# A change to a kernel

A Trainium2 kernel in Tile. Each change is traced through the code before it is run; then its result is given, and at the end why.

## The inputs

From the reference program:

~~~python
D_MODEL = 1024
BATCH = 1
SEQ = 256
DEPTH = 2
N_MEM = 256
HEAD_DIM = 64
ROT_DIM = HEAD_DIM // 4
ROPE_THETA = 500000.0
EPS = 1e-6
NEG_INF = -1e30
N_MIXERS = 3
A_HEADS = D_MODEL // HEAD_DIM
A_WIDTH = A_HEADS * HEAD_DIM
A_PATTERNS = ((128, 1), (512, 4), (2048, 16))
A_BLOCK = 64
B_HEADS = D_MODEL // (2 * HEAD_DIM)
B_WIDTH = B_HEADS * 2 * HEAD_DIM
B_QBLOCK = 128
C_HEADS = D_MODEL // HEAD_DIM
C_KV_HEADS = max(1, C_HEADS // 8)
C_GROUP = C_HEADS // C_KV_HEADS
C_Q_WIDTH = C_HEADS * HEAD_DIM
C_KV_WIDTH = C_KV_HEADS * HEAD_DIM
C_RADIUS = 128
C_BLOCK = 128
X_HEADS = 4
X_HEAD_DIM = D_MODEL // X_HEADS
_FF_RAW = -(-8 * D_MODEL // 3)
D_FF = -(-_FF_RAW // 256) * 256
N_A = len(range(0, DEPTH, N_MIXERS))
N_B = len(range(1, DEPTH, N_MIXERS))
N_C = len(range(2, DEPTH, N_MIXERS))
N_META = 16
DN_HEADS = 4
DN_DK = 128
DN_DV = 128
DN_KEY = DN_HEADS * DN_DK
DN_VAL = DN_HEADS * DN_DV
CONV_W = 4
CHUNK = 64
SA_HEADS = 8
SA_DH = 64
SA_W = SA_HEADS * SA_DH
def setup_inputs(seed=0):
    out = dict(first_inputs(seed))
    for name, value in second_inputs(seed + 1).items():
        if name != "x":
            out[name + "_2"] = value
    return out
def setup_inputs(seed=0):
    import zlib
    import numpy as np
    out = dict(_drawn_inputs(seed))
    spreads = {}
    factors = {'b_lam_q1': 5.668, 'dn_norm_g_2': 6.242, 'b_grp_2': 8.0, 'b_rtr_2': 4.083}
    for name, (base, spread) in spreads.items():
        noise = np.random.default_rng([zlib.crc32(name.encode()), seed]).standard_normal(out[name].shape)
        drawn = base * np.exp(spread * noise) if base else spread * noise
        out[name] = __import__('jax').numpy.asarray(drawn.astype(out[name].dtype))
    for name, factor in factors.items():
        out[name] = (out[name] * factor).astype(out[name].dtype)
    return out
~~~

## The kernel

This version passes the check below. Parts that the changes do not touch are left out, as marked.

~~~python
import contextlib
import itertools
import math
import numpy as np
import concourse.bass as bass
from concourse import mybir
F32 = mybir.dt.float32
F32R = mybir.dt.float32r
BF16 = mybir.dt.bfloat16
I32 = mybir.dt.int32
AF = mybir.ActivationFunctionType
ALU = mybir.AluOpType
AX = mybir.AxisListType
PSUM = bass.MemoryType.PSUM
D = 1024
S = 256
# ... lines 17 to 22 left out
def bcast_dram(ap, parts=128):
# ... lines 24 to 42 left out
        self.tc, self.nc, self.I = tc, nc, I
# ... lines 44 to 53 left out
    def turn(self, out, x, ident):
        self.nc.tensor.transpose(out, x, ident)
# ... lines 56 to 58 left out
    def copy(self, out, in_, scale=None):
# ... lines 60 to 74 left out
            x = self.act.tile([128, 2 * n, 512], F32R, name="hi" + tag, tag=tag)
            out += [x[:, 2 * i:2 * i + 2, :] for i in range(n)]
        return out
    def split(self, src, shape, g=None, hi=None):
# ... lines 79 to 81 left out
        lo = self.spl.tile(shape, F32R, name="wlo", tag="wlo")
# ... lines 83 to 96 left out
    def parts(self, w, c0, n, g=None, held=()):
        his = self.held(held if HELD else ())
        wv = w.rearrange("(k p) f -> p k f", p=128)
        got = {}
        def part(q):
            if q not in got:
                b = slice(2 * q, 2 * q + 2)
                raw = self.raw.tile([128, 2, n], F32, name="raw", tag="raw")
                self.nc.sync.dma_start(raw, wv[:, b, c0:c0 + n])
                got[q] = self.split(raw, [128, 2, n], None if g is None else g[:, b], his[q] if his else None)
            return got[q]
        return part
    def quarter(self, part, q, KB, ps, xh, xl):
        hi, lo = part(q)
# ... lines 111 to 115 left out
        part = self.parts(w, c0, n, g)
# ... lines 117 to 127 left out
        parts = [self.parts(w, c0, n, g, () if i else held) for i, c0 in enumerate(cs)]
# ... lines 129 to 150 left out
        nc.scalar.activation(junk, x, AF.Square, accum_out=ss)
# ... lines 152 to 154 left out
        hi = self.xp.tile([128, 8, 128], F32R, name="xTh", tag="xTh")
        lo = self.xp.tile([128, 8, 128], F32R, name="xTl", tag="xTl")
# ... lines 157 to 179 left out
        g = self.scr.tile([128, D], F32, name="gb", tag="gb", bufs=1)
# ... lines 181 to 188 left out
        nc.scalar.activation(junk, y, AF.Square, accum_out=st["ss"][:, half:half + 1])
# ... lines 190 to 200 left out
        st = [{}, {}]
# ... lines 202 to 223 left out
    nc, I = c.nc, c.I
    pos_i = c.cst.tile([128, 2], I32, name="pos_i")
    pos = c.cst.tile([128, 2], F32, name="pos")
# ... lines 227 to 260 left out
    tmp = c.cst.tile([128, 2, 8], F32, name="rtmp")
# ... lines 262 to 270 left out
    sh = [128, 8, 8]
# ... lines 272 to 306 left out
    st = {}
# ... lines 308 to 342 left out
    def turn(u, st):
        pt = c.pa.tile([128, 4, 128], F32, name="psP", tag="a")
        for i in range(2):
            for kt in range(2):
                c.turn(pt[:, 2 * i + kt, :], st["P"][:, i, kt * 128:(kt + 1) * 128], c.ident)
        st["PT"] = c.scr.tile([128, 4, 128], F32, name="PT", tag="PT", bufs=3)
        c.copy(st["PT"], pt)
# ... lines 350 to 373 left out
    nc, I = c.nc, c.I
    lam_init = 0.8 - 0.6 * math.exp(-0.3 * 1)
    lv = c.act.tile([128, 4, 64], F32, name="lv", tag="o0")
    for i, nm in enumerate(("b_lam_q1", "b_lam_k1", "b_lam_q2", "b_lam_k2")):
# ... lines 378 to 418 left out
    def turn(u, st):
        pt = c.pa.tile([128, 4, 128], F32, name="psP", tag="a")
        for i in range(2):
            for kt in range(2):
                c.turn(pt[:, 2 * i + kt, :], st["P"][:, i, kt * 128:(kt + 1) * 128], c.ident)
        st["PT"] = c.scr.tile([128, 4, 128], F32, name="PT", tag="PT", bufs=3)
        c.copy(st["PT"], pt)
# ... lines 426 to 450 left out
    nc, I = c.nc, c.I
# ... lines 452 to 476 left out
def cross(c, i, kv, gpost):
    nc, I = c.nc, c.I
# ... lines 479 to 482 left out
        tmp = c.scr.tile([128, 512], F32, name="qtmp", tag="qtmp", bufs=2)
        c.copy(tmp, ps, scale=r16[t])
# ... lines 485 to 488 left out
    def scores(u, st):
        t, hp = u
        P = st["P"] = c.scr.tile([128, 2, S], F32, name="P", tag="P", bufs=3)
# ... lines 492 to 499 left out
        nc.vector.tensor_reduce(m, ps, axis=AX.X, op=ALU.max, negate=True)
# ... lines 501 to 503 left out
    def turn(u, st):
        pt = c.pa.tile([128, 4, 128], F32, name="psP", tag="a")
        for j in range(2):
            for kt in range(2):
                c.turn(pt[:, 2 * j + kt, :], st["P"][:, j, kt * 128:(kt + 1) * 128], c.ident)
        st["PT"] = c.scr.tile([128, 4, 128], F32, name="PT", tag="PT", bufs=3)
        c.copy(st["PT"], pt)
# ... lines 511 to 525 left out
def ffn(c, i, gpost):
    nc, I = c.nc, c.I
# ... lines 528 to 532 left out
    NJ = DFF // 256
    post = [{}, {}]
    def down(js, hTs):
        ws = []
        for j in js:
            ws.append([])
            for half in range(2):
                raw = c.raw.tile([128, 2, 512], F32, name="raw", tag="raw")
                nc.sync.dma_start(raw, wd[:, 2 * j:2 * j + 2, half * 512:(half + 1) * 512])
                ws[-1].append(c.split(raw, [128, 2, 512]))
        last = js[-1] == NJ - 1
        order = [(half, t) for half in range(2) for t in range(2)]
        if last:
            order = [(half, t) for t in range(2) for half in range(2)]
        for half, t in order:
            for j, w, hT in zip(js, ws, hTs):
                for b in range(2):
                    c.mm3(ys[t][half], hT[0][:, b, t * 128:(t + 1) * 128], hT[1][:, b, t * 128:(t + 1) * 128],
                          w[half][0][:, b, :], w[half][1][:, b, :], j == 0 and b == 0, j == NJ - 1 and b == 1)
            if last:
                with c.tc.high_priority(PRIO):
                    c.post_half(ys[t][half], gpost, post[t], half)
                    if half:
                        c.post_end(t, post[t])
    def quarters(j, held=()):
        his = c.held(held if HELD else ())
        got = {}
        def part(q):
            if q not in got:
                b = slice(2 * q, 2 * q + 2)
                raw = c.raw.tile([128, 2, 512], F32, name="raw", tag="raw")
                nc.sync.dma_start(raw[:, :, 0:256], wgu[:, b, j * 256:(j + 1) * 256])
                nc.sync.dma_start(raw[:, :, 256:512], wgu[:, b, DFF + j * 256:DFF + (j + 1) * 256])
                got[q] = c.split(raw, [128, 2, 512], gin[:, b], his[q] if his else None)
            return got[q]
        return part
    def up(j, gu, part, q, t):
        c.quarter(part, q, 8, gu[t], *xT[t])
    def act(gu):
        hh = c.scr.tile([128, 2, 256], F32, name="hh", tag="P", bufs=3)
        for t in range(2):
            sg = c.scr.tile([128, 256], F32, name="sg", tag="sg", bufs=2)
            nc.scalar.activation(sg, gu[t][:, 0:256], AF.Silu, scale=rs[t])
            nc.vector.scalar_tensor_tensor(hh[:, t, :], gu[t][:, 256:512], rs[t], sg, op0=ALU.mult, op1=ALU.mult)
        pt = c.pa.tile([128, 2, S], F32, name="psh", tag="a")
        for t in range(2):
            for b in range(2):
                c.turn(pt[:, b, t * 128:(t + 1) * 128], hh[:, t, b * 128:(b + 1) * 128], c.ident)
        hTh = c.scr.tile([128, 2, S], F32R, name="hTh", tag="PT", bufs=3)
        hTl = c.scr.tile([128, 2, S], F32R, name="hTl", tag="hTl", bufs=2)
        nc.scalar.copy(hTh, pt)
        nc.vector.tensor_sub(hTl, pt, hTh.bitcast(F32))
        return hTh, hTl
    hTs = {}
    first = [[None, None] for _ in range(2)]
    parts = [quarters(0, ("qT", "kT")), quarters(1, ("mkT", "mv0", "mv1"))]
    for t, q in staggered(8):
        j, q = q // 4, q % 4
        if q == 0:
            first[j][t] = c.pa.tile([128, 512], F32, name="psgu", tag="a")
# ... lines 593 to 596 left out
    for j in range(2, NJ):
        gu = [c.pa.tile([128, 512], F32, name="psgu", tag="a") for _ in range(2)]
        part = quarters(j)
# ... lines 600 to 606 left out
def block1(c, dump=None):
    tc, nc, I = c.tc, c.nc, c.I
    with (
        tc.tile_pool(name="xp", bufs=4) as xp,
        tc.tile_pool(name="scr", bufs=2) as scr, tc.tile_pool(name="pa", bufs=4, space=PSUM) as pa,
        tc.tile_pool(name="py", bufs=4, space=PSUM) as py, tc.tile_pool(name="c1", bufs=1) as cst,
    ):
        c.xp, c.scr, c.pa, c.py, c.cst = xp, scr, pa, py, cst
# ... lines 615 to 620 left out
        for n, nm in enumerate(("mem_pre_g", "mem_kv_g", "ffn_pre_g")):
# ... lines 622 to 650 left out
def consts():
    i = np.arange(S)
    d = np.abs(i[:, None] - i[None, :])
    cnt = (d <= 64).astype(np.int32) + ((d % 4 == 0) & (d <= 256)) + ((d % 16 == 0) & (d <= 1024))
    lnc = np.where(cnt > 0, np.log(np.maximum(cnt, 1)), NEG).astype(np.float32)
    inv = (np.float32(500000.0) ** (-np.arange(0, 16, 2, dtype=np.float32) / 16)).astype(np.float32)
    return {"k_lnc": lnc, "k_invf": np.tile(inv, (128, 1)).astype(np.float32), "k_ident": np.eye(128, dtype=np.float32)}
NM = 16
W = S + NM
# ... lines 660 to 666 left out
def consts2(extra=None):
    p = np.arange(128)[:, None]
    j, i64 = p % 64, np.arange(64)[None, :]
    parts = {}
# ... lines 671 to 692 left out
class Area:
# ... lines 694 to 702 left out
    def at(self, o, shape):
        n = int(np.prod(shape[1:]))
        a, t = next((a, t) for a, b, t in self.t if a <= o < b)
        x = t[0:shape[0], o - a:o - a + n]
        return x if len(shape) == 2 else x.rearrange("p (a b) -> p a b", b=shape[2])
    def get(self, tag, shape):
        o, size, n = self.PLACES[tag]
        i = self.n.get(tag, 0)
# ... lines 711 to 717 stand in the diff
        self.G = 4 * len(tiles)
        self.parts = bases[-1] + n
        self.t0, self.t1 = tiles[0], tiles[-1] + 1
    def groups(self):
        for ti, t in enumerate(self.tiles):
# ... lines 723 to 728 left out
class Mixer2:
    def __init__(self, c, l, last):
        self.c, self.l, self.last = c, l, last
        self.k = c.k
        self.have = set()
        self.tiles = [0, 1] if last else [0, 1, 2]
# ... lines 735 to 738 left out
        while not all(n in self.have for n in names):
            yield WAIT
    def plan(self):
        out = [("small", 0, self.ev_small)]
        where = {"k": (512, self.ev_conv), "q": (0, self.ev_conv), "v": (1024, self.ev_conv),
                 "iq": (3592, self.ev_rope), "sq": (2056, self.ev_rope), "sk": (2568, self.ev_rope),
                 "sv": (3080, self.ev_copy), "z": (1536, self.ev_copy)}
        for nm in ORDER:
# ... lines 747 to 749 left out
    def wsplit(self, src):
        c, nc = self.c, self.c.nc
        hi = c.spl.tile([128, 8, 128], F32R, name="whi", tag="whi")
        lo = c.spl.tile([128, 8, 128], F32R, name="wlo", tag="wlo")
# ... lines 754 to 775 left out
    def projections(self):
# ... lines 777 to 783 left out
        for i, (nm, c0, ev) in enumerate(plan):
            split(i)
            hi, lo = splits.pop(i)
# ... lines 787 to 812 left out
        nc.scalar.activation(o, ps, AF.Copy, scale=cw[:, 36 + blk:37 + blk])
# ... lines 814 to 832 left out
        nc.scalar.activation(x, ps, AF.Copy, scale=1.0 if nm == "sk" else 0.125)
# ... lines 834 to 852 left out
        self.gates = c.gates[:, :, self.l, :]
# ... lines 854 to 884 left out
        for B in (BX, BM):
# ... lines 886 to 888 left out
                nc.tensor.matmul(pg[b:b + n, 0, B.t0:B.t1, :], k("U")[b:b + n, 0:n], g, start=True, stop=True)
# ... lines 890 to 893 left out
        for B in (BX, BM):
# ... lines 895 to 909 left out
        for B in (BX, BM):
# ... lines 911 to 932 left out
    def mat(self, B, tag="mat"):
        c, sh = self.c, [B.parts, B.G, B.n]
        if B is BX:
            return c.ar.get(tag + "64", sh)
        return c.mat.tile(sh, F32, name=tag + "16", tag=tag, bufs=8 if tag == "mat" else 1)
# ... lines 938 to 964 left out
        n, G, P = B.n, B.G, B.parts
        gv = lambda v: v[0:P, B.t0:B.t1, :].rearrange("p t h -> p (t h)")[:, :, None].to_broadcast([P, G, n])
        I64 = k("I64")[0:P, None, 0:n].to_broadcast([P, G, n])
# ... lines 968 to 980 left out
        n, G, P = B.n, B.G, B.parts
        FL = yield from self.factors(B, pool)
        bc = lambda m: m[0:P, None, 0:n].to_broadcast([P, G, n])
# ... lines 984 to 989 left out
        TT, T = self.mat(B), self.mat(B)
        nc.vector.tensor_mul(TT, LT, bc(k("L1")))
        nc.vector.tensor_sub(TT, bc(k("I64")), TT)
# ... lines 993 to 1000 left out
            nc.tensor.matmul(pt[b:b + n, g, :], TT[b:b + n, g, :], k("I64")[b:b + n, 0:n],
                             start=True, stop=True, skip_group_check=True)
# ... lines 1003 to 1034 left out
        n, G, P = B.n, B.G, B.parts
# ... lines 1036 to 1045 left out
        n, G = B.n, B.G
# ... lines 1047 to 1069 left out
        sc = c.sm.tile([128, 2, 3, 4], F32, name="ksc", tag="ksc")
# ... lines 1071 to 1184 left out
            on = c.tmp.tile([128, 4, 128], F32, name="on", tag="t2")
# ... lines 1186 to 1227 left out
    def index(self, t):
        c, nc, k = self.c, self.c.nc, self.k
        nk = NM + 128 * (t + 1)
        c0 = COL[t][0]
        acc = c.ar.get("acc", [128, W])
        for b in range(4):
            pss = [c.pB.tile([128, W], F32, name="psi", tag="a") for _ in range(2)]
            for j in range(2):
                nc.tensor.matmul(pss[j][:, 0:nk], self.iqT[64 * j:64 * j + 64, b, c0:c0 + 128],
                                 self.ikT[64 * j:64 * j + 64, 0:nk], start=True, stop=True)
            for j in range(2):
                h = 2 * b + j
                r = c.ar.get("rel", [128, W])
                nc.scalar.activation(r[:, 0:nk], pss[j][:, 0:nk], AF.Relu)
                if h == 0:
                    nc.vector.tensor_scalar(acc[:, 0:nk], r[:, 0:nk], self.iw[:, t, 0:1], None, op0=ALU.mult)
                else:
                    nc.vector.scalar_tensor_tensor(acc[:, 0:nk], r[:, 0:nk], self.iw[:, t, h:h + 1], acc[:, 0:nk],
                                                   op0=ALU.mult, op1=ALU.add)
            yield
        nc.vector.tensor_add(acc[:, nk - 128:nk], acc[:, nk - 128:nk], k("caus"))
        m8 = c.sm.tile([128, 8], F32, name="m8", tag="m8", bufs=2)
        for i in range(8):
            nc.vector.max(m8, acc[:, 0:nk])
            nc.vector.match_replace(out=acc[:, 0:nk], in_to_replace=m8, in_values=acc[:, 0:nk], imm_value=-3e38)
            if i % 2:
                yield
        nc.vector.tensor_scalar(acc[:, 0:nk], acc[:, 0:nk], -2e38, NEG, op0=ALU.is_gt, op1=ALU.mult)
        nc.vector.tensor_add(acc[:, nk - 128:nk], acc[:, nk - 128:nk], k("caus"))
        return acc
# ... lines 1258 to 1261 left out
        mx = c.sm.tile([128, 8], F32, name="dmx", tag="dmx", bufs=2)
# ... lines 1263 to 1322 left out
    def attend_meta(self):
        c, nc, k = self.c, self.c.nc, self.k
        sh = [NM, 4, NM]
        den = c.sm.tile([128, 8], F32, name="dden", tag="dden", bufs=2)
        mx = c.sm.tile([128, 8], F32, name="dmx", tag="dmx", bufs=2)
        Pm = c.tmp.tile([128, 8, NM], F32, name="Pm", tag="Pm", bufs=2)
        hv = lambda x, j: x[0:NM].rearrange("p (b j) -> p j b", j=2)[:, j, :]
        for j in range(2):
# ... lines 1331 to 1334 left out
            P = Pm[0:NM].rearrange("p (b j) k -> p j b k", j=2)[:, j]
# ... lines 1336 to 1345 left out
    def transposed(self):
# ... lines 1347 to 1350 left out
        for t in (0, 1, 2) if self.l else (0, 2, 1):
# ... lines 1352 to 1355 left out
            for k0 in ((0,) if t == 2 else (0, 4)):
# ... lines 1357 to 1361 left out
                hi, lo = (x[:, k0:k0 + kn, c0:c0 + n] for x in c.xT)
                nc.scalar.copy(hi, ps)
                nc.vector.tensor_sub(lo, ps, hi.bitcast(F32))
    def transposed_side(self):
# ... lines 1366 to 1374 left out
        hi, lo = (x[:, :, 0:NM] for x in c.xT)
# ... lines 1376 to 1422 left out
    def w_mms(self, ps, t, kb0, hi, lo):
        c0, n = COL[t]
        for j in range(2):
            kb = kb0 + j
            self.c.mm3(ps[0:n], self.mixT[0][:, kb, c0:c0 + n], self.mixT[1][:, kb, c0:c0 + n], hi[:, j, :], lo[:, j, :],
                       kb == 4, kb == 3)
    def w_first(self):
# ... lines 1430 to 1432 left out
        for half in range(2):
            yield from self.need("kv")
            parts = self.w_slab(half, 1)
# ... lines 1436 to 1443 left out
    def out(self):
# ... lines 1445 to 1447 left out
        hT = [c.big.tile([128, 4, W], F32, name="zT"), c.big.tile([128, 3, 512], F32, name="vb")]
        hT[1] = hT[1].rearrange("p t e -> p (t e)")[:, 0:4 * W].rearrange("p (k w) -> p k w", w=W)
        c.ahead(False)
        order, pl = [2, 0, 1] if 2 in self.tiles else [0, 1], {}
        for half in range(2):
            parts = slabs[half]
            ws = {}
# ... lines 1455 to 1476 left out
        self.c, self.st, self.small = c, {}, small
    def rows(self, which, l, g, b):
        nc, I = self.c.nc, self.c.I
# ... lines 1480 to 1498 left out
        self.c.nc.scalar.activation(h, h, AF.Identity, scale=r[0:n, 1:2], bias=r[0:n, 2:3])
# ... lines 1500 to 1513 left out
        st = self.st[2] = self.small.tile([128, 2, 6], F32, name="lst", tag="lst", bufs=3)
# ... lines 1515 to 1528 left out
def setup2(c, per):
# ... lines 1530 to 1534 left out
    c.ones = per.tile([128, 128], F32, name="ones")
    nc.vector.memset(c.ones, 1.0)
    c.ar = Area(per)
def setup2_rows(c, per):
# ... lines 1539 to 1541 left out
    c.gates = per.tile([128, 2, 2, 4], F32, name="gates")
    for l in range(2):
        nc.sync.dma_start(c.crow[49 * l:49 * l + 48, :], c.I["conv_w_2"][l].rearrange("w (b p) -> (w b) p", p=128))
        nc.sync.dma_start(c.crow[49 * l + 48:49 * l + 49, :], c.I["dn_norm_g_2"][l:l + 1, :])
# ... lines 1546 to 1581 stand in the diff
        m = c.ms.tile([128, N], F32, name=name + "m")
        nc.vector.tensor_reduce(m, x, axis=AX.X, op=ALU.max)
        t = c.ms.tile(sh, F32, name=name + "t")
        io = self.k("ior")[:, None, 0:n].to_broadcast(sh)
        nc.vector.tensor_tensor(t, x, m[:, :, None].to_broadcast(sh), op=ALU.is_equal)
        nc.vector.tensor_mul(t, t, io)
        i = c.ms.tile([128, N], F32, name=name + "i")
        nc.vector.tensor_reduce(i, t, axis=AX.X, op=ALU.min)
# ... lines 1590 to 1612 left out
    def logits(self, hT, t, half, ps, r=None):
# ... lines 1614 to 1616 left out
        for kb in range(4):
# ... lines 1618 to 1626 left out
    def route(self):
        c, nc, k, N, l, I = self.c, self.c.nc, self.k, self.N, self.l, self.c.I
        ms = c.ms
        self.hh = c.mx.tile([128, N, D], F32R, name="hhi", tag="hhi", bufs=1)
        self.hl = c.mx.tile([128, 2, D], F32R, name="hlo", tag="hlo", bufs=1)
        order = [2, 0, 1] if N == 3 else [0, 1]
# ... lines 1633 to 1658 left out
        gp = ms.tile([128, N], F32, name="gp")
        nc.vector.tensor_reduce(gp, t4, axis=AX.X, op=ALU.add)
        nc.vector.reciprocal(gp, gp)
        if N == 3:
            nc.vector.tensor_scalar(og[:, 2, :], og[:, 2, :], k("v16"), None, op0=ALU.mult)
# ... lines 1664 to 1684 left out
        pc = c.pY.tile([32, 1], F32, name="psn", tag="y")
        for t in range(N):
            nc.tensor.matmul(pc, Mf[:, t, :], c.ones16[:, 0:1], start=t == 0, stop=t == N - 1)
        key0 = ms.tile([128, N, 4], F32, name="key0")
# ... lines 1689 to 1692 left out
        self.key0 = key0
        self.ogb, self.pc, self.pp = ogb, pc, pp
# ... lines 1695 to 1697 left out
        g12 = self.g12 = ms.tile([128, 2, N], F32, name="g12")
        nc.vector.tensor_scalar(g12[:, 0], ex, 1.0, None, op0=ALU.add)
        nc.vector.reciprocal(g12[:, 0], g12[:, 0])
        nc.vector.tensor_mul(g12[:, 0], g12[:, 0], gp)
        nc.vector.tensor_mul(g12[:, 1], g12[:, 0], ex)
        if N == 3:
            nc.vector.tensor_scalar(g12[:, :, 2], g12[:, :, 2], k("v16"), None, op0=ALU.mult)
# ... lines 1705 to 1741 stand in the diff
        Gg = ms.tile([128, 1, N, 8], F32, name="Gg")
        nc.vector.tensor_reduce(Gg[:, 0], G.rearrange("p n g e -> p n e g"), axis=AX.X, op=ALU.add)
        v2 = ms.tile([128, 2, N, 8], F32, name="v2")
        nc.vector.tensor_mul(v2, self.o12, Gg.to_broadcast([128, 2, N, 8]))
        v = ms.tile([128, 2, N], F32, name="v")
        nc.vector.tensor_reduce(v, v2, axis=AX.X, op=ALU.add)
        if N == 3:
            nc.vector.tensor_scalar(v[:, :, 2], v[:, :, 2], k("out16"), None, op0=ALU.add)
            nc.vector.tensor_copy(v[64:64 + NM, :, 2], v[0:NM, :, 2])
        sh = [128, 2, N, NB]
        a = ms.tile(sh, F32, name="a")
        w = ms.tile(sh, F32, name="w")
        nc.vector.tensor_sub(a, v[:, :, :, None].to_broadcast(sh), k("io64b")[:, None, None, :].to_broadcast(sh))
        nc.vector.scalar_tensor_tensor(w, a, -OFF, a, op0=ALU.mult, op1=ALU.max)
        self.key = ms.tile([128, N, NB], F32, name="key")
        nc.vector.tensor_tensor(self.key, w[:, 0], w[:, 1], op=ALU.min)
        nc.vector.scalar_tensor_tensor(a, w, 63.5, self.g12[:, :, :, None].to_broadcast(sh), op0=ALU.is_lt, op1=ALU.mult)
        nc.vector.tensor_add(a[:, 0], a[:, 0], a[:, 1])
# ... lines 1760 to 1774 stand in the diff
            nc.sync.dma_start(r[:, :, 0:256], w("w1_2")[:, 4 * i:4 * i + 4, :])
# ... lines 1776 to 1801 stand in the diff
        terms = [(h, t) for t in range(2) for h in (self.hh, self.hl)] + ([(self.hh, 2)] if N == 3 else [])
        for u in us:
            ps = c.pX.tile([128, 2, n], F32, name="psxg", tag="x")
            for j in range(2):
                kb = 2 * u + j
                for i, (h, t) in enumerate(terms):
                    nc.tensor.matmul(ps[:, j, :], h[:, t, kb * 128:(kb + 1) * 128], Og[:, t, :],
# ... lines 1809 to 1811 left out
            nc.vector.tensor_scalar(xg[:, 2 * u + 1, :], ps[:, 1, :], g[:, 2 * u + 1:2 * u + 2], b[:, 2 * u + 1:2 * u + 2],
                                    op0=ALU.mult, op1=ALU.add)
    def back(self, Og, n, Os):
        c, nc, N = self.c, self.c.nc, self.N
        ps = c.pX.tile([128, self.no], F32, name="psO", tag="x")
        for t in range(N):
            m = 128 if t < 2 else 96
            c.turn(ps[0:n, 128 * t:128 * t + m], Og[0:m, t, :].bitcast(F32), c.ident[0:m, 0:m])
# ... lines 1820 to 1825 stand in the diff
        for u in us:
# ... lines 1827 to 1833 stand in the diff
        gu = st.pop("gu")
        gu = gu.rearrange("p (i a b) -> p i a b", i=2, b=128)
        sg = c.mx.tile([128, 2, 128], F32, name="sgm", tag="sgm")
        hm = st["hm"] = c.mx.tile([128, 2, 128], F32, name="hm", tag="hm") if hm is None else hm
        nc.scalar.activation(sg[0:n], gu[0:n, 0], AF.Silu)
        nc.vector.scalar_tensor_tensor(hm[0:n], gu[0:n, 1], gs[0:n], sg[0:n], op0=ALU.mult, op1=ALU.mult)
    def turn(self, st, n, hT=None):
        c, nc = self.c, self.c.nc
        pt = c.pX.tile([128, 2, 128], F32, name="psht", tag="x")
        hm = st.pop("hm")
        for b in range(2):
            c.turn(pt[:, b, 0:n], hm[0:n, b, :], c.ident[0:n, 0:n])
        st["hT"] = c.mx.tile([128, 2, 128], F32, name="hmT", tag="hmT") if hT is None else hT
# ... lines 1847 to 1858 stand in the diff
            yl = c.mx.tile([128, 512], F32R, name="yl", tag="yl")
# ... lines 1860 to 1866 stand in the diff
        for half, (yh, yl) in enumerate(ys):
            pool, tag = (c.pG, "g") if ln and half else (c.pS, "s")
            for t in range(2):
                ps = pool.tile([128, 512], F32, name="pssc", tag=tag)
                nc.tensor.matmul(ps, Os[0:n, 128 * t:128 * t + 128], yh[0:n], start=True, stop=False)
                nc.tensor.matmul(ps, Os[0:n, 128 * t:128 * t + 128], yl[0:n], start=False, stop=True)
                hs = c.hs[t][:, half * 512:half * 512 + 512]
                nc.vector.tensor_add(hs, hs, ps)
                if ln:
                    ln.stats(t, half)
        rs = [ln.factors(t) for t in range(2)] if ln else None
        if self.N == 3:
            ps = (c.pY if ln else c.pS).tile([64, 512], F32, name="pssm", tag="y" if ln else "s")
            for i in range(2):
                for half in range(2):
                    nc.tensor.matmul(ps, Os[0:n, 256 + 32 * half:320 + 32 * half], ys[half][i][0:n],
                                     start=(i, half) == (0, 0), stop=(i, half) == (1, 1))
            nc.vector.tensor_add(self.meta, self.meta, ps)
            if ln:
                ln.side(self.meta)
        if ln:
            for t in range(2):
                ln.finish(t, rs[t])
# ... lines 1890 to 1916 stand in the diff
        self.parts = self.parts + [c.mx.tile([128, 2048], F32, name="wx%d" % i, bufs=1) for i in range(self.n - 12)]
        many = lambda n, shape, dt, nm: [c.mx.tile(shape, dt, name=nm + str(i), tag=nm + str(i), bufs=1) for i in range(n)]
        self.xg = many(2, [128, 8, 256], F32, "xg")
        self.Og = many(2, [128, N, 256], F32R, "Og")
        self.no = 256 if N == 2 else 352
        self.Os = many(4, [128, self.no], F32R, "Os")
        if N == 3:
            self.meta = c.hs[2][0:64, 0:512]
# ... lines 1925 to 1971 stand in the diff
    c.router = []
# ... lines 1973 to 1982 left out
    with nc.allow_non_contiguous_dma(reason="gains as columns"):
        for l in range(2):
            for i, nm in enumerate(("ln1_g_2", "ln1_b_2")):
                nc.sync.dma_start(c.lncol[:, l, i, :], I[nm][l].rearrange("(k p) -> p k", p=128))
        c.ln2col = per.tile([128, 2, 8], F32, name="ln2col")
        for i, nm in enumerate(("ln2_g_2", "ln2_b_2")):
            nc.sync.dma_start(c.ln2col[:, i, :], I[nm][0].rearrange("(k p) -> p k", p=128))
# ... lines 1990 to 1996 stand in the diff
    pool = lambda nm, bufs, **k: c.tc.tile_pool(name=nm, bufs=bufs, reuse_waits="tile", **k)
    with (
        pool("mx", 2) as c.mx, pool("ms", 1) as c.ms,
        pool("pX", 2, space=PSUM) as c.pX, pool("pG", 2, space=PSUM) as c.pG,
        pool("pY", 2, space=PSUM) as c.pY, pool("pS", 2, space=PSUM) as c.pS,
    ):
        with c.tc.manual_schedule(engines={mybir.EngineType.SP}) if SPM else contextlib.nullcontext():
# ... lines 2004 to 2010 left out
def body(tc, I, out):
    nc = tc.nc
    c = Ctx(tc, nc, I)
    with tc.tile_pool(name="per", bufs=1) as per:
# ... lines 2015 to 2019 left out
        with (
            tc.tile_pool(name="act", bufs=1) as c.act, tc.tile_pool(name="raw", bufs=RAWS) as raw,
            tc.tile_pool(name="spl", bufs=HIS) as spl, tc.tile_pool(name="small", bufs=3) as small,
# ... lines 2023 to 2025 left out
        with tc.tile_pool(name="per2", bufs=1, reuse_waits="tile") as per2:
# ... lines 2027 to 2051 left out
    arrays, I = {}, {}
    for name, a in given.items():
        arrays[f"in_{name}_dram"] = a
        I[name] = nc.dram_tensor(f"in_{name}_dram", a.shape, mybir.dt.from_np(a.dtype), kind="ExternalInput").ap()
# ... lines 2056 to 2060 left out
~~~

## The check

Each version is built for the chip and then run in the instruction-level simulator with its race detector on. The run must end, and the outputs must be finite and agree with the reference within bounds. A version can fail by a data race, a semaphore race, a deadlock, NaN or inf, wrong values, a read of memory that it has not written, or a refusal by the build. The simulator fills memory that was never written with NaN and refuses most reads of bytes that still belong to an earlier tile. Tile gives a tile its slot at its first write; tiles of one tag take their slots in the order in which the code first writes them, while other ready work may be reordered; a deadlock over slots is found when the kernel is built.

## Change 1, to the kernel above

~~~diff
--- before.py
+++ after.py
@@ -711,7 +711,7 @@
         self.n[tag] = i + 1
         return self.at(o + size * (i % n), shape)
     def parts(self):
-        return [self.at(2048 * i, [128, 2048]) for i in range(12)]
+        return [self.at(2048 * i, [128, 2048]) for i in (6, 7, 8, 0, 1, 2, 3, 4, 5, 9, 10, 11)]
 class Blk:
     def __init__(self, bases, n, tiles, levels):
         self.bases, self.n, self.tiles, self.levels = bases, n, tiles, levels
@@ -1546,36 +1546,47 @@
     nc.sync.dma_start(c.gates[:, 0], bcast_dram(c.I["a_log_2"]))
     nc.sync.dma_start(c.gates[:, 1], bcast_dram(c.I["dt_bias_2"]))
 NE, DE = 32, 256
-NP = NE // 2
-NB = NE + 8
-FIRST = (0, 8, 16, 24, 4, 12, 20, 28)
+FIRST = (0, 8, 16, 24, 12)
 NF = len(FIRST)
-OFF = 1000.0
+BIG = 3
+SMALL = 24
+FREE = BIG + SMALL
+GROUPS = [2] * ((NF + BIG) // 2) + [4] * (SMALL // 4)
+START = [sum(GROUPS[:g]) for g in range(len(GROUPS) + 1)]
+NG = len(GROUPS)
+MAIN = START[NG]
+OVER = 20
+NB = MAIN + OVER
+OFF = 100000.0
 SPM = 1
 def consts3():
     p = np.arange(128)[:, None]
     q = np.arange(128)[None, :]
     row = lambda x: np.tile(np.asarray(x), (128, 1))
     first = np.isin(np.arange(NE), FIRST)
-    return {"Us128": p < q, "io64": row(np.arange(64)), "ior": row(np.arange(8) - 100), "v16": p < NM,
-            "out16": 1e5 * (p >= NM), "io64b": row(64 * np.arange(NB)), "iob": row(np.arange(NB)),
-            "st0": row(64 * (NF - first)), "g64": row(64 * np.argsort(FIRST)),
-            "few": np.where(p < NE, np.where(first[p % NE], 1e9, 0.5), 0), "own": q[:, 0:4] // 2 == p // 64}
-def part_places(n):
-    of = lambda p, i: [(p, i, b) for b in range(2)] if 0 <= p < NP else []
-    freed = [x for p in range(NP + 1) for x in of(p, 0) + of(p, 1) + of(p - 1, 2)]
-    out = {}
-    for k, x in enumerate(x for p in range(NP) for i in range(3) for x in of(p, i)):
-        out[x] = k if k < n else out[freed[k - n]]
-    rest = [k for k in range(n) if k not in (out[NP - 1, 2, 0], out[NP - 1, 2, 1])]
-    out.update({(NP, i, b): rest[2 * i + b] for i in range(3) for b in range(2)})
+    num = np.array([FIRST.index(e) if e in FIRST else 0 for e in range(NE)])
+    b = np.arange(NB)
+    big = np.where((b >= NF) & (b < NF + BIG), b - NF, np.where(b >= MAIN, b - MAIN + BIG, -1000))
+    return {"io64": row(np.arange(64)), "ior": row(np.arange(8) - 100), "v16": p < NM,
+            "out16": 1e5 * (p >= NM), "io64b": row(64 * b), "iob1": row(b + 1), "big": row(big), "iop": p,
+            "st64": np.where(p < NE, 64 * first[p % NE], 0), "r64": row(64 * first), "rnum": row(64 * num),
+            "rfree": row(64 * NF - 64 * first), "own2": q[:, 0:4] // 2 == p // 64, "own4": q[:, 0:8] // 2 == p // 32}
+def part_order():
+    out = []
+    for g, n in enumerate(GROUPS):
+        x = [(g, i, b) for i in range(3) for b in range(n)]
+        out += sorted(x, key=lambda x: x[2] + START[g] >= NF) if START[g] < NF else x
     return out
+PARTS = part_order()
+LATE = 2
 class Moe:
     def __init__(self, c, l, tiles):
         self.c, self.l, self.tiles, self.N = c, l, tiles, len(tiles)
         self.k = c.k
         self.n = 14 if l == 0 else 15
-        self.order = part_places(self.n)
+        self.at = {x: k % self.n for k, x in enumerate(PARTS)}
+        last = [self.at[x] for x in PARTS if x[0] == NG - 1]
+        self.spare = [k for k in range(self.n) if k not in last]
     def onehot(self, x, n, name, oh=None):
         c, nc, N = self.c, self.c.nc, self.N
         sh = [128, N, n]
@@ -1705,37 +1716,69 @@
     def blocks(self):
         c, nc, k, N = self.c, self.c.nc, self.k, self.N
         ms = c.ms
+        col = lambda nm: ms.tile([32, 1], F32, name=nm)
+        row = lambda nm: ms.tile([128, 32], F32, name=nm)
         pos = ms.tile([128, N, 32], F32, name="pos")
         nc.vector.tensor_copy(pos, self.pp)
-        first = lambda x: x.rearrange("p n (g e) -> p n g e", e=4)[:, :, :, 0]
-        cnt = ms.tile([32, 1], F32, name="cnt")
-        nx = ms.tile([32, 1], F32, name="nx")
-        nc.vector.tensor_copy(cnt, self.pc)
-        nc.vector.tensor_scalar(nx, cnt, k("few")[0:32], None, op0=ALU.is_gt)
-        for j in (1, 2, 3, 4):
-            nc.vector.scalar_tensor_tensor(nx, cnt, 64.0 * j + 0.5, nx, op0=ALU.is_gt, op1=ALU.add)
-        px = c.pX.tile([128, 33], F32, name="psx", tag="x")
-        nc.tensor.matmul(px[:, 0:32], nx.to_broadcast([32, 128]), k("Us")[0:32, 0:32], start=True, stop=True)
-        nc.tensor.matmul(px[0:32, 32:33], k("U")[0:32, 0:32], nx, start=True, stop=True)
-        S = ms.tile([128, 32], F32, name="S")
-        nc.vector.scalar_tensor_tensor(S, px[:, 0:32], 64.0, k("st0"), op0=ALU.mult, op1=ALU.add)
-        inc = ms.tile([32, 1], F32, name="inc")
-        nc.vector.tensor_scalar(inc, px[0:32, 32:33], float(NF), None, op0=ALU.add)
+        r, t = col("r"), col("t")
+        bs = ms.tile([32, 2], F32, name="bs")
+        nc.vector.tensor_scalar(r, self.pc, k("st64")[0:32], 0.0, op0=ALU.subtract, op1=ALU.max)
+        nc.vector.tensor_scalar(bs[:, 0:1], r, 32.5, None, op0=ALU.is_gt)
+        for j in (2, 3, 4):
+            nc.vector.scalar_tensor_tensor(bs[:, 0:1], r, 64.0 * j - 31.5, bs[:, 0:1], op0=ALU.is_gt, op1=ALU.add)
+        nc.vector.scalar_tensor_tensor(t, bs[:, 0:1], -64.0, r, op0=ALU.mult, op1=ALU.add)
+        nc.vector.tensor_scalar(bs[:, 1:2], t, 0.5, None, op0=ALU.is_gt)
+        px = c.pX.tile([128, 97], F32, name="psx", tag="x")
+        for i, (j, m) in enumerate(((0, k("Us")[0:32, 0:32]), (0, k("I64")[0:32, 0:32]), (1, k("Us")[0:32, 0:32]),
+                                    (0, c.ones[0:32, 0:1]))):
+            n = m.shape[1]
+            nc.tensor.matmul(px[:, 32 * i:32 * i + n], bs[:, j:j + 1].to_broadcast([32, 128]), m, start=True, stop=True)
+        nb = ms.tile([128, 2], F32, name="nb")
+        nc.vector.tensor_scalar(nb[:, 0:1], px[:, 96:97], float(BIG), None, op0=ALU.min)
+        nc.vector.tensor_scalar(nb[:, 1:2], px[:, 96:97], -float(BIG), 0.0, op0=ALU.add, op1=ALU.max)
+        LB, L, o, sB = row("LB"), row("L"), row("o"), row("sB")
+        nc.vector.tensor_copy(LB, px[:, 0:32])
+        nc.vector.tensor_copy(L, px[:, 32:64])
+        nc.vector.tensor_scalar(sB, px[:, 64:96], nb[:, 0:1], None, op0=ALU.add)
+        nc.vector.tensor_scalar(o, sB, FREE - 0.5, nb[:, 1:2], op0=ALU.is_ge, op1=ALU.mult)
+        nc.vector.tensor_add(sB, sB, o)
+        lo, hi, sc = col("lo"), col("hi"), col("sc")
+        j32 = ms.tile([32, 32], F32, name="j32")
+        for src, dst in ((LB, lo), (sB, sc)):
+            nc.vector.tensor_tensor_reduce(out=j32, in0=src[0:32], in1=k("I64")[0:32, 0:32], scale=1.0, scalar=0.0,
+                                           op0=ALU.mult, op1=ALU.add, accum_out=dst)
+        nc.vector.tensor_add(hi, lo, bs[:, 0:1])
+        nc.vector.scalar_tensor_tensor(sc, sc, NF + 1.0, bs[:, 1:2], op0=ALU.add, op1=ALU.mult)
         le = ms.tile([32, NB + 1], F32, name="le")
-        nc.vector.tensor_scalar(le[:, 0:NB], k("iob")[0:32], inc, None, op0=ALU.is_ge)
-        nc.vector.tensor_copy(le[:, NB:NB + 1], nx)
-        G = ms.tile([128, N, 32], F32, name="G")
-        nc.vector.tensor_add(G, pos, S[:, None, :].to_broadcast([128, N, 32]))
-        d = ms.tile([128, 1, NF], F32, name="d8")
-        nc.vector.tensor_sub(d, k("g64")[:, None, :], first(S[:, None, :]))
-        m = ms.tile([128, N, NF], F32, name="m8")
-        nc.vector.scalar_tensor_tensor(m, first(pos), 63.5, d.to_broadcast([128, N, NF]), op0=ALU.is_lt, op1=ALU.mult)
-        nc.vector.tensor_add(first(G), first(G), m)
+        e = le[:, 0:NB]
+        nc.vector.tensor_scalar(e, k("big")[0:32], lo, None, op0=ALU.is_ge)
+        nc.vector.scalar_tensor_tensor(e, k("big")[0:32], hi, e, op0=ALU.is_lt, op1=ALU.mult)
+        nc.vector.scalar_tensor_tensor(e, k("iob1")[0:32], sc, e, op0=ALU.is_equal, op1=ALU.add)
+        nc.vector.tensor_reduce(le[:, NB:NB + 1], le[:, MAIN:NB], axis=AX.X, op=ALU.add)
         pe = c.pX.tile([1, NB + 1], F32, name="pse", tag="x")
-        nc.tensor.matmul(pe, c.ones[0:32, 0:1], le, start=True, stop=True)
+        nc.tensor.matmul(pe[:, 0:NB], k("iop")[0:32], le[:, 0:NB], start=True, stop=True)
+        nc.tensor.matmul(pe[:, NB:NB + 1], c.ones[0:32, 0:1], le[:, NB:NB + 1], start=True, stop=True)
         self.ii = ms.tile([1, NB + 1], I32, name="ii")
-        nc.vector.tensor_scalar(self.ii[:, 0:NB], pe[:, 0:NB], NE - 1.0, None, op0=ALU.min)
-        nc.vector.tensor_scalar(self.ii[:, NB:NB + 1], pe[:, NB:NB + 1], float(NF), None, op0=ALU.add)
+        nc.vector.tensor_copy(self.ii, pe)
+        T = row("T")
+        nc.vector.scalar_tensor_tensor(T, L, 64.0, k("r64"), op0=ALU.mult, op1=ALU.add)
+        nc.vector.tensor_sub(sB, sB, L)
+        nc.vector.scalar_tensor_tensor(sB, sB, 64.0, k("rfree"), op0=ALU.mult, op1=ALU.add)
+        nc.vector.scalar_tensor_tensor(LB, LB, 64.0, k("rfree"), op0=ALU.mult, op1=ALU.add)
+        bc = lambda x: x[:, None, :].to_broadcast([128, N, 32])
+        G, m = (ms.tile([128, N, 32], F32, name=nm) for nm in "Gm")
+        nc.vector.tensor_add(G, pos, bc(LB))
+        nc.vector.tensor_scalar(G, G, 64.0 * (NF + BIG) - 0.5, 64.0 * (MAIN - NF - BIG), op0=ALU.is_ge, op1=ALU.mult)
+        nc.vector.tensor_sub(LB, LB, sB)
+        nc.vector.tensor_add(G, G, bc(LB))
+        nc.vector.tensor_tensor(m, pos, bc(T), op=ALU.is_lt)
+        nc.vector.tensor_mul(G, G, m)
+        nc.vector.tensor_add(G, G, bc(sB))
+        nc.vector.tensor_tensor(m, pos, bc(k("r64")), op=ALU.is_lt)
+        nc.vector.tensor_add(pos, pos, G)
+        nc.vector.tensor_sub(G, bc(k("rnum")), G)
+        nc.vector.tensor_mul(G, G, m)
+        nc.vector.tensor_add(G, G, pos)
         s4 = [128, N, 4, 8]
         G = G.rearrange("p n (g e) -> p n g e", e=8)
         nc.vector.tensor_mul(G, G, self.ogb)
@@ -1760,15 +1803,15 @@
         self.C = ms.tile([128, N, NB, 2], F32R, name="C")
         nc.scalar.copy(self.C[:, :, :, 0], a[:, 0])
         nc.vector.tensor_sub(self.C[:, :, :, 1], a[:, 0], self.C[:, :, :, 0].bitcast(F32))
-    def places(self, p):
-        return [[self.parts[self.order[p, i, b]].rearrange("p (k f) -> p k f", f=D if i == 2 else 512) for i in range(3)]
-                for b in range(2)]
-    def load(self, p, b, i, e):
+    def place(self, k, i):
+        return self.parts[k].rearrange("p (k f) -> p k f", f=D if i == 2 else 512)
+    def places(self, g):
+        return [[self.place(self.at[g, i, b], i) for i in range(3)] for b in range(GROUPS[g])]
+    def load(self, r, i, e):
         c, nc, I, l = self.c, self.c.nc, self.c.I, self.l
         def w(nm):
             a = I[nm][l, e] if isinstance(e, int) else I[nm][l][bass.ds(e, 1)].rearrange("a k f -> (a k) f")
             return a.rearrange("(k p) f -> p k f", p=128)
-        r = self.places(p)[b][i]
         if i == 2:
             nc.sync.dma_start(r, w("w2_2"))
         else:
@@ -1776,26 +1819,25 @@
             nc.sync.dma_start(r[:, :, 256:512], w("w3_2")[:, 4 * i:4 * i + 4, :])
     def ahead(self, rest):
         self.parts = self.c.ar.parts()
-        for p in range(2):
-            for i in range(3):
-                for b in range(2):
-                    if rest == ((p, i, b) == (1, 1, 0)):
-                        self.load(p, b, i, FIRST[2 * p + b])
+        for k, (g, i, b) in enumerate(PARTS[0:12]):
+            if rest == (k == LATE):
+                self.load(self.place(k, i), i, FIRST[START[g] + b])
     def slots(self, b, n, Og, key=None):
         nc, k = self.c.nc, self.k
         key = self.key if key is None else key
-        sh = [128, n, 64]
+        sh = [128, n, Og.shape[2] // n]
         for t in range(self.N):
-            nc.vector.tensor_tensor(Og[:, t, :].rearrange("p (e s) -> p e s", e=n), k("io64")[:, None, :].to_broadcast(sh),
+            nc.vector.tensor_tensor(Og[:, t, :].rearrange("p (e s) -> p e s", e=n),
+                                    k("io64")[:, None, 0:sh[2]].to_broadcast(sh),
                                     key[:, t, b:b + n, None].to_broadcast(sh), op=ALU.is_equal)
-    def gates(self, p, Og, gs):
-        c, nc = self.c, self.c.nc
-        gp = c.pX.tile([128, 4], F32, name="psgt", tag="x")
+    def gates(self, b, n, Og, gs):
+        c, nc = self.c, self.c.nc
+        gp = c.pX.tile([128, 2 * n], F32, name="psgt", tag="x")
         for t in range(self.N):
-            nc.tensor.matmul(gp, Og[:, t, :], self.C[:, t, 2 * p:2 * p + 2, :], start=t == 0, stop=t == self.N - 1)
-        j = c.ms.tile([128, 4], F32, name="jg", tag="jg", bufs=2)
-        nc.vector.tensor_tensor_reduce(out=j, in0=gp, in1=self.k("own"), scale=1.0, scalar=0.0, op0=ALU.mult, op1=ALU.add,
-                                       accum_out=gs)
+            nc.tensor.matmul(gp, Og[:, t, :], self.C[:, t, b:b + n, :], start=t == 0, stop=t == self.N - 1)
+        j = c.ms.tile([128, 8], F32, name="jg", tag="jg", bufs=2)
+        nc.vector.tensor_tensor_reduce(out=j[:, 0:2 * n], in0=gp, in1=self.k("own%d" % n), scale=1.0, scalar=0.0,
+                                       op0=ALU.mult, op1=ALU.add, accum_out=gs)
     def gather(self, Og, xg, n, us):
         c, nc, N = self.c, self.c.nc, self.N
         g, b = (c.lncol[:, self.l, i, :] for i in range(2))
@@ -1820,6 +1862,7 @@
         nc.scalar.copy(Os[0:n], ps[0:n])
     def up(self, st, xg, ws, us):
         c, nc = self.c, self.c.nc
+        n = 128 // len(ws)
         if "gu" not in st:
             st["gu"] = c.pG.tile([128, 512], F32, name="psgu", tag="g")
         gu = st["gu"]
@@ -1827,7 +1870,7 @@
             for j in range(4):
                 kb = 4 * u + j
                 for b, w in enumerate(ws):
-                    nc.tensor.matmul(gu[64 * b:64 * b + 64], xg[:, kb, 64 * b:64 * b + 64], w[u][:, j, :],
+                    nc.tensor.matmul(gu[n * b:n * b + n], xg[:, kb, n * b:n * b + n], w[u][:, j, :],
                                      start=kb == 0, stop=kb == 7, skip_group_check=True)
     def act(self, st, gs, n, hm=None):
         c, nc = self.c, self.c.nc
@@ -1847,12 +1890,12 @@
         nc.scalar.copy(st["hT"][:, :, 0:n], pt[:, :, 0:n])
     def down(self, st, ws, n):
         c, nc = self.c, self.c.nc
-        hT, st["y"] = st.pop("hT"), []
+        hT, st["y"], s = st.pop("hT"), [], n // len(ws)
         for half in range(2):
             py = c.pY.tile([128, 512], F32, name="psy", tag="y")
             for fb in range(2):
                 for b, w in enumerate(ws):
-                    end = nc.tensor.matmul(py[64 * b:64 * b + 64], hT[:, fb, 64 * b:64 * b + 64],
+                    nc.tensor.matmul(py[s * b:s * b + s], hT[:, fb, s * b:s * b + s],
                                      w[2][:, fb, half * 512:half * 512 + 512], start=fb == 0, stop=fb == 1,
                                      skip_group_check=True)
             yh = c.mx.tile([128, 512], F32R, name="yh", tag="yh")
@@ -1860,7 +1903,6 @@
             nc.scalar.copy(yh[0:n], py[0:n])
             nc.vector.tensor_sub(yl[0:n], py[0:n], yh[0:n].bitcast(F32))
             st["y"].append((yh, yl))
-        return end
     def scatter(self, st, Os, n, ln=None):
         c, nc = self.c, self.c.nc
         ys = st.pop("y")
@@ -1890,27 +1932,36 @@
     def number(self, i, top, **k):
         return self.c.nc.values_load(self.ii[0:1, i:i + 1], min_val=0, max_val=top,
                                      skip_runtime_bounds_check_because="from whole numbers in that range", **k)
-    def load_pair(self, p, at=None):
-        es = [FIRST[2 * p + b] if p < NF // 2 else self.number(2 * p + b, NE - 1, engines=[mybir.EngineType.SP]) for b in range(2)]
-        for i in range(3):
-            for b in range(2):
-                self.load(p if at is None else at, b, i, es[b])
+    def load_group(self, g):
+        es = {}
+        for k, (h, i, b) in enumerate(PARTS):
+            if h == g and k >= 12:
+                B = START[g] + b
+                if b not in es:
+                    es[b] = FIRST[B] if B < NF else self.number(B, NE - 1, engines=[mybir.EngineType.SP])
+                self.load(self.place(self.at[h, i, b], i), i, es[b])
     def further(self, nb, p):
         c = self.c
         with c.tc.If(nb > 2 * p):
-            self.load_pair(p, NP)
-            Og, xg, Os, st = self.Og[1][:, :, 0:128], self.xg[1][:, :, 0:128], self.Os[1], {}
-            self.slots(2 * p, 2, Og)
-            self.gates(p, Og, self.gs[1])
+            es = [self.number(MAIN + 2 * p + b, NE - 1, engines=[mybir.EngineType.SP]) for b in range(2)]
+            def part(i):
+                r = [self.place(self.spare[b], i) for b in range(2)]
+                for b in range(2):
+                    self.load(r[b], i, es[b])
+                return r
+            Og, xg, Os, gs, st = self.Og[1][:, :, 0:128], self.xg[1][:, :, 0:128], self.Os[2], self.gs[2], {}
+            self.slots(MAIN + 2 * p, 2, Og)
+            self.gates(MAIN + 2 * p, 2, Og, gs)
             self.gather(Og, xg, 128, range(4))
             self.back(Og, 128, Os)
-            self.up(st, xg, self.places(NP), range(2))
+            for u in range(2):
+                self.up(st, xg, [{u: r} for r in part(u)], (u,))
             tmp = self.xg[1][:, :, 128:256]
-            self.act(st, self.gs[1], 128, tmp[:, 0:2])
+            self.act(st, gs, 128, tmp[:, 0:2])
             self.turn(st, 128, tmp[:, 2:4])
-            self.down(st, self.places(NP), 128)
+            self.down(st, [{2: r} for r in part(2)], 128)
             self.scatter(st, Os, 128)
-            if p + 1 < NB // 2:
+            if p + 1 < OVER // 2:
                 self.further(nb, p + 1)
     def run(self, nxt):
         c, nc, l, N = self.c, self.c.nc, self.l, self.N
@@ -1925,47 +1976,44 @@
         self.gs = many(4, [128, 1], F32, "gs")
         self.route()
         st = {}
-        def quad(q, part):
+        def two(q, part):
             Og, xg = self.Og[q % 2], self.xg[q % 2]
+            b, n = START[2 * q], GROUPS[2 * q]
             ogs = [Og[:, :, 128 * i:128 * i + 128] for i in range(2)]
             if part == 0:
-                self.slots(4 * q, 4, Og, None if q else self.key0)
+                self.slots(b, 2 * n, Og, None if q else self.key0)
             self.gather(Og, xg, 256, (2 * part, 2 * part + 1))
             if q == 0 and part:
                 self.blocks()
             if part == (q == 0):
                 for i in range(2):
-                    self.gates(2 * q + i, ogs[i], self.gs[(2 * q + i) % 4])
+                    self.gates(b + n * i, n, ogs[i], self.gs[(2 * q + i) % 4])
             self.back(ogs[part], 128, self.Os[(2 * q + part) % 4])
-        quad(0, 0)
-        tokens = lambda p: self.xg[p // 2 % 2][:, :, 128 * (p % 2):128 * (p % 2) + 128]
-        for p in range(NP):
-            if p > 1:
-                self.load_pair(p)
-            w, st[p] = self.places(p), {}
-            self.up(st[p], tokens(p), w, (0,))
-            if p:
-                self.turn(st[p - 1], 128)
-            else:
-                quad(0, 1)
-            self.up(st[p], tokens(p), w, (1,))
-            self.act(st[p], self.gs[p % 4], 128)
-            if p:
-                self.down(st[p - 1], self.places(p - 1), 128)
-            if p < NP - 2:
-                quad(p // 2 + 1, p % 2)
-            if p == NP - 2:
-                gb = self.xg[0].rearrange("p k s -> p (k s)")
+        two(0, 0)
+        last = NG - 1
+        for g in range(NG):
+            if g == last:
+                self.further(self.number(NB, OVER), 0)
+                gb = self.xg[1].rearrange("p k s -> p (k s)")
                 ln = LayerNorm(c, c.ms)
                 ln.rows(2, l, gb[:, 0:D], gb[:, D:2 * D])
-            if p:
-                self.scatter(st.pop(p - 1), self.Os[(p - 1) % 4], 128)
-        last = NP - 1
-        self.further(self.number(NB, NB), NP)
+            w, st[g] = self.places(g), {}
+            xg = self.xg[g // 2 % 2][:, :, 128 * (g % 2):128 * (g % 2) + 128]
+            if g + 1 < NG and g:
+                self.load_group(g + 1)
+            self.up(st[g], xg, w, (0,))
+            if g == 0:
+                two(0, 1)
+            self.up(st[g], xg, w, (1,))
+            self.act(st[g], self.gs[g % 4], 128)
+            if g:
+                self.scatter(st.pop(g - 1), self.Os[(g - 1) % 4], 128)
+            if g < NG - 2:
+                two(g // 2 + 1, g % 2)
+            self.turn(st[g], 128)
+            self.down(st[g], w, 128)
         if nxt:
             nxt.ahead()
-        self.turn(st[last], 128)
-        self.down(st[last], self.places(last), 128)
         self.scatter(st.pop(last), self.Os[last % 4], 128, ln)
 def setup3(c, per):
     nc, I = c.nc, c.I
@@ -1990,7 +2038,10 @@
     c.ones16 = per.tile([128, 128], BF16, name="ones16")
     nc.vector.memset(c.ones16, 1.0)
     c.Us16 = per.tile([128, 128], BF16, name="Us16")
-    nc.vector.tensor_copy(c.Us16, c.k("Us128"))
+    nc.vector.memset(c.Us16, 0.0)
+    nc.vector.memset(c.Us16[0:64, 64:128], 1.0)
+    for i in (0, 64):
+        nc.vector.tensor_copy(c.Us16[i:i + 64, i:i + 64], c.k("Us")[i:i + 64])
     c.rt = per.tile([128, 2, 36], F32, name="rt")
     c.lg = per.tile([128, 3, 36], F32, name="lg")
 def block2_moe(c, m, nxt):
~~~

### Trace

Step 1. Hunks in order.
- `Area.parts`: the same twelve 2048-column pieces in a new order, with area pieces 6, 7, 8 first.
- Constants: `FIRST` shrinks to 5. `GROUPS`, `START`, `MAIN`, `OVER` and `PARTS` are new, `NB` is redefined, and `consts3` gets new names.
- `Moe.__init__`: `self.at` maps part number k to `k % self.n`; `spare` is new.
- `blocks`: new block assignment arithmetic, using `px` [128,97] and `pe` in tag "x".
- `place`/`places`/`load`/`ahead`: loads are addressed by part.
- `slots`/`gates`: a block is 64 or 32 slots wide.
- `up`/`down`: PSUM rows in steps of 64 or 32.
- `load_group`, `further`, `run`: new order of loads and compute.
- `setup3`: `Us16` is assembled from `Us`.

Step 2. Constants. NF = 5, so `GROUPS` = [2]*4 + [4]*6 and NG = 10. `START` = 0, 2, 4, 6, 8, 12, 16, 20, 24, 28, 32. MAIN = 32 = 5 + 27, which agrees with NF + FREE. NB = 52. `PARTS` has 6 entries for each of groups 0 to 3 (k = 0..23) and 12 for each of groups 4 to 9 (k = 24..95).

Step 3. Does `ahead` still load the late piece alone? The removed test picked (1,1,0), which is k = 8 and lies at area piece 8. The new LATE = 2 picks `parts[2]`, which the new list makes area piece 8. The same bytes stay late. k = 0..11 cover groups 0 and 1, blocks 0..3, so `FIRST[START[g] + b]` stays inside 5 entries.

Step 4. Are the new constants written before use? `big`, `iop`, `iob1`, `st64`, `r64`, `rnum`, `rfree`, `own2` and `own4` are all returned by `consts3`; the loader that puts them in SBUF is left out. `Us128` has lost its reader, because `Us16` is now zeroed, given ones at rows 0:64, columns 64:128, and filled with two diagonal blocks from `k("Us")`. That is the strict order over 128, provided `Us` holds the strict 64 pattern on both halves (its definition is left out).

Step 5. `blocks` operands. `px[:, 32*i:32*i+n]` gives columns 0:32, 32:64, 64:96 and 96:97 of one bank, each a single start/stop matmul, so no partial sum is lost to another group's start. `tensor_copy(LB, px...)` and its neighbours have one PSUM input each, as the Trainium skill's PSUM page requires. `pe` is read once. `le[:, MAIN:NB]` is written by the preceding three operations on `e`. `tensor_tensor_reduce` on `j32` has both inputs starting at partition 0, the same quadrant. Nothing illegal shows here.

Step 6. 32-row tiles. With `len(ws)` = 4, `gu[n*b:n*b+n]` starts at partitions 0, 32, 64 and 96, the legal column-tile positions by the Trainium skill's TensorE page. The zero region is per bank × quadrant, so the four accumulations do not clear one another. In `down`, s = 32 behaves alike, and K is the full 128. For `gates`, n = 4 makes gp [128,8] against `own4` [128,8]; n = 2 makes [128,4] against `own2`. The shapes agree.

Step 7. Token buffers. Group g uses `xg[g // 2 % 2]`, and `two(g // 2 + 1, g % 2)` fills the other one. `two(1,·)` runs at g = 0, 1 into index 1; groups 2 and 3 read index 1; `two(2,·)` at g = 2, 3 writes index 0. Consistent. `slots(b, 2*n)` at q = 2 covers blocks 8..15 at 32 slots each, 256 in all. At g = 9 the live gates and `Os` are index 1, and group 8's `Os` is index 0; `further` uses index 2, last used by group 6. No clash.

Step 8. Weight pieces: does `load_group(g + 1)` overwrite something still to be read? The loop has
`if g + 1 < NG and g: self.load_group(g + 1)`
and afterwards `self.up(st[g], xg, w, (0,))`, `up(... (1,))` and `self.down(st[g], w, 128)`. The pieces are fixed tiles (`bufs=1`, and slices of `Area`), not rotated ones, so dependencies follow the code's order on the same bytes. By hand with n = 14:
- g = 1 loads group 2, k = 12..17, into pieces 12, 13, 0, 1, 2, 3. Group 1 holds 6..11. Group 0's `up` and `down` were written earlier, so this is fine.
- g = 2 loads group 3, k = 18..23, into 4..9. Group 2 holds 12, 13, 0..3. Fine.
- g = 3 loads group 4, k = 24..35, into 10, 11, 12, 13, 0, 1, 2, 3, 4, 5, 6, 7. Group 3 holds 4..9, and none of its reads has been written yet. Pieces 4..7 are overwritten first.

Step 9. What does `up` of group 3 then read? Pieces 4 and 5 are its (3,0,0) and (3,0,1), its first w1/w3 halves; 6 and 7 are its second halves. The loads for k = 32..35 are (4,2,0..3), w2 weights viewed with f = D. Tile orders `up(3)` after those DMA writes, because the reads come later in the code. The bytes are written and finite, so neither the race detector nor the NaN fill sees anything. The product, however, uses w2 rows of other experts.

Step 10. Does this touch live tokens? Group 3 is blocks 6 and 7, overflow blocks that may be empty, so the next trips matter. At g = 4, group 4 is k = 24..35 and group 5 is k = 36..47. k = 38..47 land on the pieces of k = 24..33, so ten of twelve pieces are replaced before `up(4)`. The same holds for g = 5..8. Groups 4 to 9 hold the blocks of up to 24 experts' tokens. With n = 15 (l = 1) the offset is 15, and k = 39..47 replace k = 24..32: nine of twelve. Two groups need 24 pieces and 14 or 15 exist, so no arrangement of `at` rescues this order.

Step 11. Could manual scheduling of SP change it? `manual_schedule(engines={SP})` wraps a body that is left out. As printed, the loads stand before the reads, and nothing printed turns those reads back to the older contents. Could it deadlock instead? The load for k = 32 waits only on accesses written earlier, such as `up(0)` and `down(0)`, never on `up(3)`, so no cycle follows.

Step 12. `further` at g = 9 stands after group 8's `down`, and `spare` excludes group 9's pieces. That part is orderly, and `xg[1]` is reused for `gb` only after it.

Step 13. Weighing. The certain fault is step 8: from g = 3 on, the next group's weights replace the current group's before use, on every schedule. Nothing printed points to an earlier build refusal, though tag names in left-out lines cannot be checked. The forecast is finite outputs that differ widely from the reference.

Verdict before the run: it gives wrong values (chance of passing: 6 in 100).

### Result

The version deadlocked.

~~~text
DeadlockException: Deadlock detected!
Tile yh_12184 (needed by I-12072, BassTileConditionalBlock from kernel.py::1945) is waiting for a slot of tag 'yh' (without tag= or offset=, a tile's tag is its name) of pool 'mx' (bufs=2); all of that tag's slots are held by yh_12048, yh_12061.
If the tiles on a line above must be live at the same time, raise bufs= for their tag or give some of them another tag.
  line 2108, in kernel: with _tile.TileContext(nc, schedule_with_timeline_sim=True) as tc:
~~~

## Trying a fix

The conditional block I-12072, at line 1945 of the kernel, needs yh_12184 from tag 'yh' of 'mx', with 2 slots. `down` first writes one `yh` per half, so yh_12048 and yh_12061 are likely group 8's pair. Their last reader, `scatter(st.pop(g - 1), ...)`, is written at g = 9 after `further`, a line the change put at the loop's top. That scatter's matmuls, which read `yh`, write tiles of tag `s`, and the block's scatter first writes its own tiles of that tag earlier in the code, so they wait for the block, while the block waits for its slots. A repair must put group 8's scatter before `further`; more `yh` slots would leave `yl` short too. Step 8's separate fault holds: `load_group(g + 1)` precedes group g's reads, with 14 pieces for two groups of 12. It belongs after `down`.

~~~diff
--- before.py
+++ after.py
@@ -1994,4 +1994,5 @@
         for g in range(NG):
             if g == last:
+                self.scatter(st.pop(g - 1), self.Os[(g - 1) % 4], 128)
                 self.further(self.number(NB, OVER), 0)
                 gb = self.xg[1].rearrange("p k s -> p (k s)")
@@ -2000,6 +2001,4 @@
             w, st[g] = self.places(g), {}
             xg = self.xg[g // 2 % 2][:, :, 128 * (g % 2):128 * (g % 2) + 128]
-            if g + 1 < NG and g:
-                self.load_group(g + 1)
             self.up(st[g], xg, w, (0,))
             if g == 0:
@@ -2007,5 +2006,5 @@
             self.up(st[g], xg, w, (1,))
             self.act(st[g], self.gs[g % 4], 128)
-            if g:
+            if 0 < g < last:
                 self.scatter(st.pop(g - 1), self.Os[(g - 1) % 4], 128)
             if g < NG - 2:
@@ -2013,4 +2012,6 @@
             self.turn(st[g], 128)
             self.down(st[g], w, 128)
+            if g + 1 < NG and g:
+                self.load_group(g + 1)
         if nxt:
             nxt.ahead()
~~~

Group 8's `yh` and `yl` now have their last readers before the conditional block, so its two halves can take both slots. Each group's weights are read before the next group's loads reuse their pieces, and those loads wait only on earlier reads. `Os[2]`, `gs[2]` and `xg[1]` are free in `further`. The remaining risks are the ten nested blocks, tag names in left-out lines and the untested block arithmetic; they weigh less than the two closed faults. Chance of passing: 80 in 100.

The patched version passed the check.

The run confirms that the build completes and the outputs agree with the reference; the patched version was not run on a chip. The patch cures the deadlock for the check. No run tested the moved `load_group` alone. The 14 pieces hold for layer 0: the second layer has 15. The word "must" in the try is too strong: another tag for group 8's `yh` and `yl`, as the message suggests, would also end this wait, if SBUF has room for it; no run tried that. Given up: loads written ahead of `up`. Loads into pieces that an `up` reads could instead follow that `up`; those into pieces that `down` reads have to stay after it.

## Why change 1 failed

The rule, that a slot frees only after its tile's last access (here its last reader), comes from Tile's releases; the message itself names the waiting tile, the block that needs it and the tiles that hold the slots, not their readers. An `If` is scheduled as one unit, so it cannot start with part of its slots. The pre-change kernel was protected by order: its last loop trip scattered the previous pair before `further`, and the last `down` came after.

On a chip. The build stops while the instructions are being ordered, so no program exists and nothing reaches a chip.

The trace in hindsight. Step 12 went wrong: it noted that `further` "stands after group 8's `down`" and called this "orderly". That position is the fault, because group 8's scatter had not been written yet. Step 7 checked the indices of `Os` and `gs` across `further` but never the slots of `yh` and `yl`. Step 11 asked about deadlock only for the weight load of k = 32. Two `yh` from the `down` before the block hold both slots of `pool("mx", 2)`, and each `down` in the ten nested levels inside it needs two more.

Steps 8 to 10 describe an overwrite of weights before use. Their piece numbers recount correctly, and the printed order supports it, but it was not run because the build stopped earlier. The patched version calls `load_group(g + 1)` after group g's `down`; its pass shows that the new order works, not what the old one would have given.

Step 13 ranked this overwrite first, though a slot deadlock is met at build. Its sentence that nothing printed points to an earlier build refusal is false: the pool, the two `yh` tiles of each `down` and the place of `further` are all printed. Step 10 also calls blocks 6 and 7 overflow blocks; they are `BIG` blocks, and the overflow starts at `MAIN` = 32.

To carry over. When a change leaves a conditional block between a producer and its consumer, count the slots of every tag live across the block against the tiles first written inside it, and check whether the consumer must wait for the block.
